# A change to a kernel

A Trainium2 kernel in Tile for eight cores. Each change is traced through the code before it is run; then its result is given, and at the end why.

## The inputs

From the reference program:

~~~python
D_MODEL = 1024
BATCH = 1
SEQ = 512
DEPTH = 1
GRID_W = 64
CTX_LEN = 256
HEAD_DIM = 64
ROPE_THETA = 10000.0
NORM_EPS = 1e-6
Q_BLOCK = 128
DIFF_HEADS = 4
DIFF_V_DIM = 2 * HEAD_DIM
DIFF_WIDTH = DIFF_HEADS * DIFF_V_DIM
GQA_Q_HEADS = 8
GQA_KV_HEADS = 2
GQA_GROUP = GQA_Q_HEADS // GQA_KV_HEADS
GQA_WIDTH = GQA_Q_HEADS * HEAD_DIM
MIX_WIDTH = DIFF_WIDTH + GQA_WIDTH
GQA_KV_WIDTH = GQA_KV_HEADS * HEAD_DIM
IN_COLS = 3 * DIFF_WIDTH + GQA_WIDTH + 2 * GQA_KV_WIDTH
_IN_SPLITS = (DIFF_WIDTH, 2 * DIFF_WIDTH, 3 * DIFF_WIDTH,
              3 * DIFF_WIDTH + GQA_WIDTH, 3 * DIFF_WIDTH + GQA_WIDTH + GQA_KV_WIDTH)
PEER_HEADS = 8
PEER_N_KEYS = 128
PEER_N_EXPERTS = PEER_N_KEYS * PEER_N_KEYS
PEER_QUERY_DIM = 256
PEER_HALF = PEER_QUERY_DIM // 2
PEER_TOPK = 16
PEER_CHUNK = 128
kernel_name = "hymba_diffattn_gqa_peer_dit"
_drawn_inputs = setup_float32
def setup_float32(seed: int = 0) -> dict:
    key = jax.random.key(0)
    ks = jax.random.split(key, 24)
    D = D_MODEL
    nrm = lambda k, shape, s: jax.random.normal(k, shape, jnp.float32) * s
    return {
        "x": nrm(ks[0], (BATCH, SEQ, D), 1.0),
        "c": nrm(ks[1], (BATCH, D), 1.0),
        "ctx": nrm(ks[2], (BATCH, CTX_LEN, D), 1.0),
        "c_ctx": nrm(ks[3], (D,), 1.0),
        "w_mod": nrm(ks[4], (DEPTH, D, 6 * D), 0.5 * D ** -0.5),
        "b_mod": nrm(ks[5], (DEPTH, 6 * D), 0.01),
        "norm1_g": 1.0 + nrm(ks[6], (DEPTH, D), 0.02),
        "norm2_g": 1.0 + nrm(ks[7], (DEPTH, D), 0.02),
        "w_in": nrm(ks[8], (DEPTH, D, IN_COLS), D ** -0.5),
        "w_out": nrm(ks[9], (DEPTH, MIX_WIDTH, D), MIX_WIDTH ** -0.5),
        "diff_lq1": nrm(ks[10], (DEPTH, HEAD_DIM), 0.1),
        "diff_lk1": nrm(ks[11], (DEPTH, HEAD_DIM), 0.1),
        "diff_lq2": nrm(ks[12], (DEPTH, HEAD_DIM), 0.1),
        "diff_lk2": nrm(ks[13], (DEPTH, HEAD_DIM), 0.1),
        "diff_subln_g": 1.0 + nrm(ks[14], (DEPTH, DIFF_V_DIM), 0.02),
        "gqa_q_norm_g": 1.0 + nrm(ks[15], (DEPTH, HEAD_DIM), 0.02),
        "gqa_k_norm_g": 1.0 + nrm(ks[16], (DEPTH, HEAD_DIM), 0.02),
        "peer_wq": nrm(ks[17], (DEPTH, D, PEER_HEADS * PEER_QUERY_DIM), D ** -0.5),
        "peer_subkeys": nrm(ks[18], (DEPTH, PEER_HEADS, 2, PEER_N_KEYS, PEER_HALF), PEER_HALF ** -0.5),
        "peer_u": nrm(ks[19], (DEPTH, PEER_N_EXPERTS, D), D ** -0.5),
        "peer_v": nrm(ks[20], (DEPTH, PEER_N_EXPERTS, D), (PEER_HEADS * PEER_TOPK) ** -0.5),
        "final_norm_g": 1.0 + nrm(ks[21], (D,), 0.02),
    }
def setup_float32(seed=0):
    import zlib
    import numpy as np
    out = dict(_drawn_inputs(seed))
    spreads = {}
    factors = {'b_mod': 5.908,
     'norm1_g': 8.0,
     'norm2_g': 8.0,
     'diff_lq1': 8.0,
     'diff_lq2': 4.989,
     'diff_subln_g': 8.0,
     'gqa_q_norm_g': 8.0,
     'gqa_k_norm_g': 8.0,
     'peer_wq': 3.715,
     'peer_subkeys': 3.704,
     'peer_u': 4.157,
     'peer_v': 3.704,
     'final_norm_g': 2.743}
    for name, (base, spread) in spreads.items():
        noise = np.random.default_rng([zlib.crc32(name.encode()), seed]).standard_normal(out[name].shape)
        drawn = base * np.exp(spread * noise) if base else spread * noise
        out[name] = __import__('jax').numpy.asarray(drawn.astype(out[name].dtype))
    for name, factor in factors.items():
        out[name] = (out[name] * factor).astype(out[name].dtype)
    return out
def setup_inputs():
    return {k: jnp.asarray(v).astype(jnp.bfloat16) for k, v in setup_float32(0).items()}
~~~

## The kernel

This version passes the check below. Parts that the changes do not touch are left out, as marked.

~~~python
import contextlib
import math
import ml_dtypes
import numpy as np
import concourse.bass as bass
from concourse import mybir
BF = mybir.dt.bfloat16
F16 = mybir.dt.float16
F32 = mybir.dt.float32
U32 = mybir.dt.uint32
I32 = mybir.dt.int32
AF = mybir.ActivationFunctionType
OP = mybir.AluOpType
AX = mybir.AxisListType
EPS = 1e-6
LIMIT = 172032
KEEP = ("x1T", "h2", "gfr", "qT", "wq")
def input_shard_spec():
    eight = ("core_a", "core_b", "hbm")
    return {
        "peer_wq": (None, None, eight),
        "peer_subkeys": (None, eight, None, None, None),
        "peer_u": (None, eight, None),
        "peer_v": (None, eight, None),
    }
# ... lines 26 to 29 left out
    rows, cols = n // 64, n % 64
# ... lines 31 to 41 left out
def kernel(tc, ins, outs):
    nc = tc.nc
    V, S, P, T, SY = nc.vector, nc.scalar, nc.gpsimd, nc.tensor, nc.sync
# ... lines 45 to 55 left out
    iota = np.tile(np.arange(128, dtype=np.float32), (128, 1))
    iota16 = np.tile(np.repeat(np.arange(16, dtype=np.float32), 16), (128, 1))
# ... lines 58 to 62 left out
    with contextlib.ExitStack() as st:
        cp = st.enter_context(tc.sbuf_pool(name="cp", bufs=1))
        fx = st.enter_context(tc.sbuf_pool(name="fx", bufs=1))
        wk = st.enter_context(tc.sbuf_pool(name="wk", bufs=2))
        ps = st.enter_context(tc.psum_pool(name="ps", bufs=1))
        def bank(shape, dt, name, tag="b"):
            return ps.tile(shape, dt, name=name, tag=tag, bufs=2)
        def bank2(name):
            return ps.tile([128, 1024], F32, name=name, tag="s2", bufs=2)
        held, freed = [], []
        def big(shape, dt, name):
            size = -(-int(np.prod(shape[1:])) * mybir.dt.size(dt) // 32) * 32
            if size <= 600 or name in KEEP:
                return fx.tile(shape, dt, name=name)
            spots = {0, LIMIT - size} | {b for _, b, _ in held} | {a - size for a, _, _ in held if a >= size}
            spots |= {e for pair in freed for e in pair}
            best = None
            for lo in spots:
                hi = lo + size
                if hi > LIMIT or any(a < hi and lo < b for a, b, _ in held):
                    continue
                age = max([n + 1 for n, (a, b) in enumerate(freed) if a < hi and lo < b], default=0)
                key = (age, lo if size > 2100 else -lo, lo)
                if best is None or key < best:
                    best = key
            assert best is not None, (name, size, sorted(held))
            lo = best[2]
            held.append((lo, lo + size, name))
            return cp.tile(shape, dt, name=name, offset=lo)
        def done(*names):
            for n in names:
                for h in [x for x in held if x[2] == n]:
                    held.remove(h)
                    freed.append(h[:2])
        mod1 = big([128, 8, 4], F32, "mod1")
        mod2 = big([128, 8, 4], F32, "mod2")
        oR = big([128, 768], F16, "oR")
        hT = big([128, 8, 512], F16, "hT")
        cr = [big([128, 3, 16], BF, f"cr{q}") for q in range(4)]
        Gr = [big([128, 8, 256], BF, f"Gr{q}") for q in range(4)]
        pr = [[big([128, 512], BF, f"pr{q}{h}") for h in range(2)] for q in range(4)]
        yr = [big([128, 1024], BF, f"yr{q}") for q in range(4)]
        shared = [mod1[:], mod2[:], oR[:], hT[:]] + [t[:] for t in cr + Gr + sum(pr, []) + yr]
        cc = st.enter_context(tc.collective(replica_groups=[list(range(8))], shared_outs=shared, sems=24))
        sem = list(cc.sems)
        def send(dst, src, i, **kw):
            inc = cc.remote_dma_broadcast_einops(dst, src, remote_sem=sem[i], **kw)
            cc.wait_inc(sem[i], inc, acquire=[dst])
        ms = tc.manual_schedule()
        ms.__enter__()
        S.preload_act_table_set("natural_log_exp_and_others")
        pid = SY.partition_id()
        rows = big([81, 128], BF, "rows")
        S.dma_start(out=rows[0:8, :], in_=ins["c"][0].rearrange("(k p) -> k p", p=128))
        S.dma_start(out=rows[8:16, :], in_=ins["c_ctx"][:].rearrange("(k p) -> k p", p=128))
        bcst_t = big([128, 1536], BF, "bcst_t")
        SY.dma_start(out=bcst_t[:, 0:128], in_=bcst_d[:, 0:128])
# ... lines 120 to 123 left out
        for i in range(2):
            SY.dma_start(out=xn[1 + i][:], in_=ins["x"][0].rearrange("(q p) d -> p q d", p=128)[:, 2 * i : 2 * i + 2, :])
        SY.dma_start(out=rows[16:64, :], in_=ins["b_mod"][0].rearrange("(k p) -> k p", p=128))
        SY.dma_start(out=rows[64:72, :], in_=ins["norm1_g"][0].rearrange("(k p) -> k p", p=128))
        idb = bcst_t[:, 0:128]
        iofx = bcst_t[:, 128:384].rearrange("p (a k) -> p a k", a=16)
        rselb = bcst_t[:, 384:1408].rearrange("p (g f) -> p g f", g=8)
# ... lines 131 to 134 left out
        QL = big([128, 4, 2, 128], F16, "QL")
        P.memset(QL[:], 0.0)
        def rsqrt_mean(dst, src, n):
            S.activation(dst, src, AF.Ln, scale=1.0 / n, bias=epst[: dst.shape[0], :])
            S.activation(dst, dst, AF.Exp, scale=-0.5)
        rp = bank([128, 16], BF, "rp")
        T.transpose(rp[:], rows[0:16, :], idb[0:16, 0:16])
        cols = big([128, 81], F32, "cols")
# ... lines 143 to 148 left out
        CV = big([128, 8, 2, 2], F16, "CV")
# ... lines 150 to 168 left out
        idh = big([128, 128], F16, "idh")
# ... lines 170 to 200 left out
        idf = cst_t[:, 0:128]
# ... lines 202 to 207 left out
        def sq(q):
            junk = wk.tile([128, 1024], BF, name="junk", bufs=1)
            S.activation(junk[:], xn[q // 2][:, q % 2, :], AF.Square, accum_out=ss[:, q : q + 1])
        def xtrans(q, copy=V.tensor_copy):
            xp = bank([128, 8, 128], BF, "xp", tag="u")
            for k in range(8):
                T.transpose(xp[:, k, :], xn[q // 2][:, q % 2, k * 128 : (k + 1) * 128], idb)
            copy(xT[:, :, q * 128 : (q + 1) * 128], xp[:])
# ... lines 216 to 225 left out
        A = big([128, 8, 2], F32, "A")
        AH = big([128, 8, 2], F32, "AH")
        AL = big([128, 8, 2], F32, "AL")
        B = big([128, 8, 2], F32, "B")
        SH = big([128, 8, 2, 2], F16, "SH")
# ... lines 231 to 240 left out
        FH = [big([128, 8, 128], F16, f"FH{i}") for i in range(3)]
        FL = [big([128, 8, 128], F16, f"FL{i}") for i in range(3)]
        FV = [big([128, 8, 192], F16, f"FV{i}") for i in range(2)]
        def fold(i, c0, w, late=False):
            for k in range(8):
                V.tensor_scalar_mul(FH[i][:, k, :], wi[:, k, c0 : c0 + 128], AH[:, k, w : w + 1])
            for k in range(0, 8, 2):
                V.tensor_scalar_mul(FL[i][:, k, :], wi[:, k, c0 : c0 + 128], AL[:, k, w : w + 1])
            if not late:
                fold_odd(i, c0, w)
        def fold_odd(i, c0, w):
            for k in range(1, 8, 2):
                S.activation(FL[i][:, k, :], wi[:, k, c0 : c0 + 128], AF.Copy, scale=AL[:, k, w : w + 1])
# ... lines 254 to 262 left out
        def shift(c0, c1):
            for k in range(8):
                T.matmul(shp[:, c0:c1], lhsT=SH[:, k, :, :].rearrange("p w h -> p (w h)"), rhs=wi[:, k, c0:c1], start=(k == 0), stop=(k == 7))
            S.copy(shw[:, 0, c0:c1], shp[:, c0:c1])
            V.tensor_sub(shw[:, 1, c0:c1], shp[:, c0:c1], shw[:, 0, c0:c1])
        def spread(dst, parts):
            for w, c0, c1, o in parts:
                for a in range(2):
                    T.matmul(dst[:, o : o + c1 - c0], lhsT=selt[:, w * 128 : (w + 1) * 128], rhs=shw[:, a, c0:c1], start=(a == 0), stop=(a == 1))
        CT = big([128, 2, 4, 2, 64], F32, "CT")
        ST = big([128, 2, 4, 2, 64], F32, "ST")
# ... lines 274 to 287 left out
        for w in range(2):
            P.tensor_mul(FV[w][:], wi[:, :, 256:448], A[:, :, w].unsqueeze(2).to_broadcast([128, 8, 192]))
        done("xn0", "xn1", "xn2", "rope")
        Y = big([128, 2, 4, 2, 64], F32, "Y")
        Yc = big([128, 2, 2, 64], F32, "Yc")
        VV = big([128, 6, 192], F16, "VV")
        ssg = big([128, 10], F32, "ssg")
        rsg = big([128, 10], F32, "rsg")
        Z = big([128, 2, 4, 2, 64], F32, "Z")
        t2 = big([128, 2, 4, 2, 64], F32, "t2")
        sqc = big([128, 2, 64], F32, "sqc")
        QH = big([128, 4, 2, 2, 64], F16, "QH")
        KN = big([128, 6, 2, 2, 64], F16, "KN")
        KT = [big([128, 768], F16, f"KT{hd}") for hd in range(2)]
        QHT = [big([128, 2, 512], F16, f"QT{hd}") for hd in range(2)]
        PK, PQ, PV = [None] * 2, [None] * 2, [None] * 3
        def project(dst, q, parts):
            for n_, W_ in enumerate(parts):
                for k in range(8):
                    T.matmul(dst, lhsT=xT[:, k, q * 128 : (q + 1) * 128], rhs=W_[:, k, :],
                             start=(n_ == 0 and k == 0), stop=(n_ == len(parts) - 1 and k == 7))
        fh = lambda t: t.rearrange("p h d -> p (h d)")
        def split_k(sl, Zk):
            S.copy(KN[:, sl, :, 0, :], Zk)
            V.tensor_sub(KN[:, sl, :, 1, :], Zk, KN[:, sl, :, 0, :])
        def trans_k(lo, n, copy):
            kp = bank([128, 2, n * 128], F16, "kp", tag="u")
            for hd in range(2):
                for j in range(n):
                    T.transpose(kp[:, hd, j * 128 : (j + 1) * 128], KN[:, lo + j, hd, :, :].rearrange("p a d -> p (a d)"), idh[:])
            for hd in range(2):
                copy(KT[hd][:, lo * 128 : (lo + n) * 128], kp[:, hd, :])
        def split_q(sl):
            zf = Z[:, 0, sl, :, :].rearrange("p q h d -> p (q h) d")
            qh = QH[:, sl, :, :, :].rearrange("p q h a d -> p (q h) a d")
            S.copy(qh, zf.unsqueeze(2).to_broadcast([128, zf.shape[1], 2, 64]))
            V.tensor_sub(QL[:, sl, :, 0:64], Z[:, 0, sl, :, :], QH[:, sl, :, 0, :])
        def trans_q(a):
            for hd in range(2):
                qp = bank([128, 2, 256], F16, "qp", tag="u")
                for j in range(2):
                    T.transpose(qp[:, 0, j * 128 : (j + 1) * 128], QH[:, 2 * a + j, hd, :, :].rearrange("p a d -> p (a d)"), idh[:])
                    T.transpose(qp[:, 1, j * 128 : (j + 1) * 128], QL[:, 2 * a + j, hd, :], idh[:])
                (S.copy if hd == 0 else V.tensor_copy)(QHT[hd][:, :, a * 256 : (a + 1) * 256], qp[:])
        def rope_views(g, j):
            sl = slice(2 * j, 2 * j + 2)
            f = lambda t: t[:, g, sl, :, :].rearrange("p q h d -> p (q h d)")
            hv = lambda t: f(t).rearrange("p (a h i) -> p a h i", h=2, i=16)
            return sl, f, hv
        def rope_swap(g, j, o, eng=V):
            sl, f, hv = rope_views(g, j)
            sqx = wk.tile([128, 2, 64], F32, name="sqx", bufs=2)
            S.activation(sqx[:], Y[:, g, sl, 1, :], AF.Square)
            eng.tensor_mul(hv(t2)[:, :, 0, :], hv(Y)[:, :, 1, :], hv(ST)[:, :, 0, :])
            V.tensor_mul(hv(t2)[:, :, 1, :], hv(Y)[:, :, 0, :], hv(ST)[:, :, 1, :])
            V.tensor_reduce(ssg[:, o : o + 2], sqx[:], axis=AX.X, op=OP.add)
        def rope_sum(g, j):
            sl, f, hv = rope_views(g, j)
            V.tensor_mul(f(Z), f(Y), f(CT))
            V.tensor_add(f(Z), f(Z), f(t2))
        def rope_norm(g, j, o):
            Zg = Z[:, g, 2 * j : 2 * j + 2, 1, :]
            V.tensor_mul(Zg, Zg, rsg[:, o : o + 2].unsqueeze(2).to_broadcast([128, 2, 64]))
        def rs_norm(o, n):
            rsqrt_mean(rsg[:, o : o + n], ssg[:, o : o + n], 64)
        def evac(g, j):
            src, off = (PK[j], shb_k[:, 0, :]) if g else (PQ[j], shb_v[:, 0:128])
            (PK if g else PQ)[j] = None
            for i in range(2):
                q = 2 * j + i
                V.scalar_tensor_tensor(fh(Y[:, g, q, :, :]), src[:, i * 128 : (i + 1) * 128], rs[:, 2 + q : 3 + q], off, op0=OP.mult, op1=OP.add)
        def project_v(t):
            if PV[t // 2] is None:
                PV[t // 2] = bank([128, 384], F32, "pv", tag="s2" if t // 2 == 2 else "b")
            project(PV[t // 2][:, (t % 2) * 192 : (t % 2 + 1) * 192], t, (FV[1 if t < 2 else 0],))
        def evac_v(t):
            o = 320 if t < 2 else 128
            V.scalar_tensor_tensor(VV[:, t, :], PV[t // 2][:, (t % 2) * 192 : (t % 2 + 1) * 192], rs[:, t : t + 1],
                                   shb_v[:, o : o + 192], op0=OP.mult, op1=OP.add)
            if t % 2:
                PV[t // 2] = None
        def mod2_part(mps2, j):
            for k in range(8):
                for h in range(2):
                    T.matmul(mps2[:, j : j + 1], lhsT=wm2[:, k, j * 128 : (j + 1) * 128], rhs=CV[:, k, h, 0:1],
                             start=(k == 0 and h == 0), stop=(k == 7 and h == 1))
        shift(0, 128)
        PKc = bank([128, 256], F32, "pkc", tag="s2")
        for q in range(2):
            project(PKc[:, q * 128 : (q + 1) * 128], q, (FH[1], FL[1]))
        PK[0] = bank([128, 256], F32, "pk0", tag="s2")
        project(PK[0][:, 0:128], 2, (FH[0], FL[0]))
        sk = bank([128, 256], F32, "sk")
# ... lines 381 to 401 left out
        spread(sv, ((0, 128, 448, 0), (1, 256, 448, 320)))
        rope_sum(1, 0)
        rope_norm(1, 0, 4)
        for j in range(2):
            V.scalar_tensor_tensor(Yc[:, j, 1, :], Yc[:, j, 1, :], rsg[:, 6 + j : 7 + j], gkf[:, 0, 1, :], op0=OP.mult, op1=OP.mult)
        evac(1, 1)
        split_k(slice(0, 2), Yc[:])
        split_k(slice(2, 4), Z[:, 1, 0:2, :, :])
        rope_swap(1, 1, 8)
        rs_norm(8, 2)
        S.copy(shb_v[:], sv[:])
        del sv, sk
        rope_sum(1, 1)
        PQ[0] = bank([128, 256], F32, "pq0", tag="u")
        for q in range(2):
            project(PQ[0][:, q * 128 : (q + 1) * 128], 2 + q, (FH[2], FL[2]))
        rope_norm(1, 1, 8)
        split_k(slice(4, 6), Z[:, 1, 2:4, :, :])
        evac(0, 0)
        rope_swap(0, 0, 0)
        rs_norm(0, 2)
        trans_k(0, 4, V.tensor_copy)
        PQ[1] = bank([128, 256], F32, "pq1", tag="s2")
        for q in range(2):
            project(PQ[1][:, q * 128 : (q + 1) * 128], 4 + q, (FH[2], FL[2]))
        trans_k(4, 2, S.copy)
        for t in (4, 5, 0, 1):
            project_v(t)
        rope_sum(0, 0)
        rope_norm(0, 0, 0)
        split_q(slice(0, 2))
        for t in (4, 5):
            evac_v(t)
        trans_q(0)
        evac(0, 1)
        done("FH0", "FH1", "FH2", "FL0", "FL1", "FL2")
        osb = big([128, 4, 192], F16, "osb")
        pts = [big([128, 768], F16, f"pt{i}") for i in range(4)]
        pTs = [big([128, 768], F16, f"pT{i}") for i in range(3)]
        st_ = {}
        def score(u):
            hd, q = u % 2, u // 2
            sp = bank2("sp")
            for a in range(2):
                lq = QHT[hd][:, a, q * 128 : (q + 1) * 128]
                T.matmul(sp[:, 0:512], lhsT=lq, rhs=KT[hd][:, 0:512], start=(a == 0), stop=(a == 1))
                T.matmul(sp[:, 512:768], lhsT=lq, rhs=KT[hd][:, 512:768], start=(a == 0), stop=(a == 1))
            nm = wk.tile([128, 1], F32, name="nm", bufs=4)
            V.tensor_reduce(nm[:], sp[:, 0:768], axis=AX.X, op=OP.max, negate=True)
            sm = wk.tile([128, 1], F32, name="sm", bufs=4)
            S.activation(pts[u % 4][:], sp[:, 0:768], AF.Exp, bias=nm[:], accum_out=sm[:])
            st_[u] = sm
        def ptrans(u):
            pt, pT = pts[u % 4], pTs[u % 3]
            pp = bank([128, 768], F16, "pp", tag="u")
            for kt in range(6):
                T.transpose(pp[:, kt * 128 : (kt + 1) * 128], pt[:, kt * 128 : (kt + 1) * 128], idh[:])
            (S.copy if u in (1, 3, 5) else V.tensor_copy)(pT[:], pp[:])
            V.reciprocal(st_[u][:], st_[u][:])
        def values(u):
            hd, q = u % 2, u // 2
            c0, c1 = (0, 128) if hd == 0 else (128, 192)
            op_ = bank([128, 128], F32, "op_")
            for kt in range(6):
                T.matmul(op_[:, 0 : c1 - c0], lhsT=pTs[u % 3][:, kt * 128 : (kt + 1) * 128], rhs=VV[:, kt, c0:c1], start=(kt == 0), stop=(kt == 5))
            S.activation(osb[:, q, c0:c1], op_[:, 0 : c1 - c0], AF.Copy, scale=st_[u][:])
        def prepare():
            rp3 = bank([128, 81], BF, "rp3")
            T.transpose(rp3[:], rows[0:81, :], idb[0:81, 0:81])
            V.tensor_copy(cols[:, 72:81], rp3[:, 72:81])
            n2 = cols[:, 72:80]
            sub = cols[:, 80:81]
            lpr = big([128, 2, 64], F32, "lpr")
            lv = lamv[:].rearrange("p (a b) d -> p a b d", b=2)
            V.tensor_mul(lpr[:], lv[:, :, 0, :], lv[:, :, 1, :])
            ls = big([128, 2], F32, "ls")
            V.tensor_reduce(ls[:], lpr[:], axis=AX.X, op=OP.add)
            S.activation(ls[:], ls[:], AF.Exp)
            nlam = big([128, 1], F32, "nlam")
            lam_init = 0.8 - 0.6 * math.exp(0.0)
            V.tensor_sub(nlam[:], ls[:, 1:2], ls[:, 0:1])
            V.tensor_scalar_add(nlam[:], nlam[:], -lam_init)
            subg = big([128, 1], F32, "subg")
            V.tensor_scalar_mul(subg[:], sub, 1.0 - lam_init)
            xoT = big([128, 8, 64], BF, "xoT")
            xop = bank([128, 8, 64], BF, "xop")
            for k in range(8):
                T.transpose(xop[:, k, :], xo[:, k * 128 : (k + 1) * 128], idb[0:64, 0:64])
            S.copy(xoT[:], xop[:])
            skT = big([128, 2, 128], BF, "skT")
            skp = bank([128, 2, 128], BF, "skp")
            for a in range(2):
                T.transpose(skp[:, a, :], skn[:, a, :], idb)
            S.copy(skT[:], skp[:])
            fgp = bank([128, 8], BF, "fgp")
            T.transpose(fgp[:], fgr[:], idb[0:8, 0:8])
            fgc = big([128, 8], F32, "fgc")
            V.tensor_copy(fgc[:], fgp[:])
            return n2, nlam, subg, xoT, skT, fgc
        score(0)
        score(1)
        for t in range(2, 4):
            project_v(t)
        rope_swap(0, 1, 2)
        for t in range(2):
            evac_v(t)
        score(2)
        ptrans(0)
        for t in range(2, 4):
            evac_v(t)
        rs_norm(2, 2)
        rope_sum(0, 1)
        rope_norm(0, 1, 2)
        done("xT", "wi", "shw", "selt", "FV0", "FV1")
        score(3)
        split_q(slice(2, 4))
        ptrans(1)
        values(0)
        trans_q(1)
        for u in range(4, 8):
            score(u)
            ptrans(u - 2)
            values(u - 3)
        for u in (6, 7):
            ptrans(u)
            values(u - 1)
        values(7)
        send(oR[:], osb[:].rearrange("p q d -> p (q d)"), 2, rearrange="R (S p) f -> S (R p) f")
        done("KN", "QH", "QL", "KT0", "KT1", "QT0", "QT1", "VV", "pt0", "pt1", "pt2", "pt3", "pT0", "pT1", "pT2")
        done("CT", "ST", "Y", "Yc", "Z", "t2", "sqc", "gkf", "shb_k", "shb_v", "wm2")
        u_src = ins["peer_u"][0].rearrange("(i p) d -> p i d", p=128)
        uT, uns = [], []
        def u_load(c, after=None):
            uT.append(big([128, 8, 256], BF, f"uT{c}"))
            uns.append(big([128, 2, 1024], BF, f"un{c}"))
            if after is not None:
                P.tensor_copy(uns[c][:, 0, 0:1], after)
            SY.dma_start(out=uns[c][:], in_=u_src[:, c * 2 : c * 2 + 2, :])
        def u_trans(i, eng, tag="u"):
            up = bank([128, 8, 128], BF, "up", tag=tag)
            for k in range(8):
                T.transpose(up[:, k, :], uns[i // 2][:, i % 2, k * 128 : (k + 1) * 128], idb)
            eng(uT[i // 2][:, :, (i % 2) * 128 : (i % 2 + 1) * 128], up[:])
            if i % 2 == 1:
                done(f"un{i // 2}")
        for c in range(4):
            u_load(c)
        n2, nlam, subg, xoT, skT, fgc = prepare()
        mps2 = bank([128, 4], F32, "mps2")
        for j in range(4):
            mod2_part(mps2, j)
        mine2 = big([128, 4], F32, "mine2")
        V.tensor_copy(mine2[:], mps2[:])
        send(mod2[:], mine2[:], 1, repeat="R p f -> S p R f")
        del mps2
        iox = big([128, 128, 16], BF, "iox")
        P.tensor_copy(iox[:], bcst_t[:, 1408:1536].unsqueeze(2).to_broadcast([128, 128, 16]))
        ebase = big([128, 16], F32, "ebase")
        P.memset(ebase[:], math.e)
        oRv = oR[:].rearrange("p (q d) -> p q d", q=4)
        dp = bank([128, 4, 128], F16, "dp")
        gp = bank([128, 4, 64], F32, "gp")
        idv = idh[:].rearrange("p (r s t) -> p r s t", r=4, s=2)
        for q in range(4):
            T.transpose(dp[:, q, :], oRv[:, q, 0:128], idh[:])
        for s in range(2):
            for q in range(4):
                T.matmul(gp[s * 64 : (s + 1) * 64, q, :], lhsT=oRv[:, q, 128:192], rhs=idv[:, :, s, :], start=True, stop=True)
        dpv = dp[:].rearrange("p q (h s t) -> p q h s t", h=4, s=2)
        OT = big([128, 2, 4, 4, 16], F16, "OT")
        od = big([128, 16, 16], F32, "od")
        dpv = dp[:].rearrange("p q (h s t) -> p (q h) s t", h=4, s=2)
        nl1 = big([128, 16, 16], F32, "nl1")
        V.tensor_scalar_mul(nl1[:], dpv[:, :, 1, :], nlam[:])
        V.tensor_add(od[:], nl1[:], dpv[:, :, 0, :])
        S.copy(OT[:, 1, :, :, :], gp[:].rearrange("p q (r t) -> p q r t", r=4))
        u_trans(0, S.copy)
        sqd = big([128, 256], BF, "sqd")
        odf = od[:].rearrange("p a t -> p (a t)")
        V.tensor_mul(sqd[:], odf, odf)
        dsp = bank([128, 256], F32, "dsp")
        T.matmul(dsp[:], lhsT=ones[:], rhs=sqd[:], start=True, stop=True)
        xps_ = bank([128, 8, 64], F32, "xps_")
        def out_proj(part):
            for dt in range(8):
                for h in range(4):
                    T.matmul(xps_[:, dt, :], lhsT=wo[:, part * 4 + h, dt * 128 : (dt + 1) * 128], rhs=OT[:, part, :, h, :],
                             start=(part == 1 and dt == 0 and h == 0), stop=(part == 0 and dt == 7 and h == 3))
# ... lines 590 to 593 left out
        rsqrt_mean(rsd[:], dsp[:], 128)
        V.scalar_tensor_tensor(OT[:, 0, :, :, :].rearrange("p q h t -> p (q h t)"), odf, subg[:],
                               rsd[:], op0=OP.mult, op1=OP.mult)
        out_proj(0)
        m2 = big([128, 32], F32, "m2")
        V.tensor_add(m2[:], mod2[:].rearrange("p r f -> p (r f)"), bm[:, 16:48])
        g1, B2, g2 = m2[:, 0:8], m2[:, 8:16], m2[:, 24:32]
        reps = [big([128, 16, 8], F32, f"rep{a}") for a in range(2)]
        for a, src in enumerate((g2, fgc[:])):
            P.tensor_copy(reps[a][:], src.unsqueeze(1).to_broadcast([128, 16, 8]))
        A2 = big([128, 8], F32, "A2")
        V.scalar_tensor_tensor(A2[:], m2[:, 16:24], 1.0, n2, op0=OP.add, op1=OP.mult)
        x1T = big([128, 8, 64], F32, "x1T")
        sq1 = big([128, 8, 64], BF, "sq1")
        xa = big([128, 8, 64], F32, "xa")
        xst = big([128, 4, 16, 8], F32, "xst")
        halves = [slice(0, 4), slice(4, 8)]
        for hs in halves:
            V.tensor_mul(x1T[:, hs, :], xps_[:, hs, :], g1[:, hs].unsqueeze(2).to_broadcast([128, 4, 64]))
            V.tensor_add(x1T[:, hs, :], x1T[:, hs, :], xoT[:, hs, :])
            S.activation(sq1[:, hs, :], x1T[:, hs, :], AF.Square)
        P.tensor_copy(xst[:], x1T[:].rearrange("p g (q t) -> p q t g", q=4))
        V.tensor_mul(xa[:], x1T[:], A2[:].unsqueeze(2).to_broadcast([128, 8, 64]))
        s1p = bank([128, 64], F32, "s1p")
        for k in range(8):
            T.matmul(s1p[:], lhsT=ones[:], rhs=sq1[:, k, :], start=(k == 0), stop=(k == 7))
        rs2 = big([128, 64], F32, "rs2")
        rsqrt_mean(rs2[:], s1p[:], 1024)
        V.tensor_mul(xa[:], xa[:], rs2[:].unsqueeze(1).to_broadcast([128, 8, 64]))
        h2 = big([128, 8, 64], F16, "h2")
        V.tensor_add(h2[:], xa[:], B2.unsqueeze(2).to_broadcast([128, 8, 64]))
        done("wo", "osb", "xoT", "OT", "nl1", "od", "sqd", "rsd", "sq1", "xa", "xo")
        send(hT[:], h2[:].rearrange("p k t -> p (k t)"), 3, repeat="R p f -> S p R f")
        act = big([128, 4, 16, 128], BF, "act")
        for i in range(1, 10):
            u_trans(i, S.copy if i % 2 == 1 else V.tensor_copy, ("u", "s2")[i // 2 % 2])
        x1g = big([128, 4, 128], F32, "x1g")
        xpg = bank([128, 4, 128], F32, "xpg")
        for q in range(4):
            T.transpose(xpg[:, q, :], xst[:, q, :, :].rearrange("p t g -> p (t g)"), idf)
        V.tensor_copy(x1g[:], xpg[:])
        gfr = big([128, 2, 128], F32, "gfr")
        gfp = bank([128, 2, 128], F32, "gfp")
        for a in range(2):
            T.transpose(gfp[:, a, :], reps[a][:].rearrange("p t g -> p (t g)"), idf)
        V.tensor_copy(gfr[:], gfp[:])
        def hk(k):
            return hT[:, :, k * 64 : (k + 1) * 64]
        qT = big([128, 2, 4, 8, 16], F16, "qT")
        for a in range(2):
            qp_ = bank([128, 8, 4, 16], F32, "qp_")
            for k in range(8):
                T.matmul(qp_[:], lhsT=wq[:, k, a * 128 : (a + 1) * 128], rhs=hk(k), start=(k == 0), stop=(k == 7))
            (S.copy if a else V.tensor_copy)(qT[:, a, :, :, :].rearrange("p q r t -> p r q t"), qp_[:])
        scs, parts = {}, {}
        def route_scores(q):
            sc = bank([128, 2, 128], F32, "sc")
            for a in range(2):
                T.matmul(sc[:, a, :], lhsT=qT[:, a, q, :, :].rearrange("p r t -> p (r t)"), rhs=skT[:, a, :], start=True, stop=True)
            scs[q] = sc
        def route_top(q):
            sc = scs[q]
            v16 = wk.tile([128, 2, 16], F32, name="v16")
            ix = wk.tile([128, 2, 16], U32, name="ix")
            w1 = wk.tile([128, 2, 128], F32, name="w1", bufs=1)
            both = range(2)
            for a in both:
                V.max(v16[:, a, 0:8], sc[:, a, :])
            for a in both:
                V.match_replace(w1[:, a, :], in_to_replace=v16[:, a, 0:8], in_values=sc[:, a, :], imm_value=-3e38)
            for a in both:
                V.max_index(ix[:, a, 0:8], v16[:, a, 0:8], sc[:, a, :])
            for a in both:
                V.max(v16[:, a, 8:16], w1[:, a, :])
            for a in both:
                V.max_index(ix[:, a, 8:16], v16[:, a, 8:16], w1[:, a, :])
            ixf = wk.tile([128, 2, 16], BF, name="ixf")
            V.tensor_copy(ixf[:], ix[:])
            cand = wk.tile([128, 16, 16], F32, name="cand")
            V.tensor_tensor(cand[:], v16[:, 0, :].unsqueeze(2).to_broadcast([128, 16, 16]),
                            v16[:, 1, :].unsqueeze(1).to_broadcast([128, 16, 16]), op=OP.add)
            cf = cand[:].rearrange("p a b -> p (a b)")
            best = wk.tile([128, 16], F32, name="best")
            pos = wk.tile([128, 16], U32, name="pos")
            w2 = wk.tile([128, 256], F32, name="w2")
            V.max(best[:, 0:8], cf)
            V.max_index(pos[:, 0:8], best[:, 0:8], cf)
            V.match_replace(w2[:], in_to_replace=best[:, 0:8], in_values=cf, imm_value=-3e38)
            V.max(best[:, 8:16], w2[:])
            V.max_index(pos[:, 8:16], best[:, 8:16], w2[:])
            ex = wk.tile([128, 16], F32, name="ex")
            zs = wk.tile([128, 1], F32, name="zs")
            V.tensor_scalar(ex[:], best[:], best[:, 0:1], None, op0=OP.subtract)
            P.tensor_tensor(ex[:], ebase[:], ex[:], op=OP.pow)
            ab = wk.tile([128, 2, 16], U32, name="ab")
            V.tensor_scalar(ab[:, 0, :], pos[:], 4, None, op0=OP.logical_shift_right)
            V.tensor_scalar(ab[:, 1, :], pos[:], 15, None, op0=OP.bitwise_and)
            abf = wk.tile([128, 2, 16], BF, name="abf")
            V.tensor_copy(abf[:], ab[:])
            ct = wk.tile([128, 3, 16], BF, name="ct")
            eq = wk.tile([128, 2, 16, 16], BF, name="eq")
            V.tensor_tensor(eq[:], abf[:].unsqueeze(2).to_broadcast([128, 2, 16, 16]),
                            iofx.unsqueeze(1).to_broadcast([128, 2, 16, 16]), op=OP.is_equal)
            V.tensor_mul(eq[:], eq[:], ixf[:].unsqueeze(3).to_broadcast([128, 2, 16, 16]))
            with nc.allow_low_precision("key indices below 128 are exact in bf16"):
                V.tensor_reduce(ct[:, 0:2, :], eq[:].rearrange("p c a k -> p c k a"), axis=AX.X, op=OP.add)
            parts[q] = ct, ex, zs
        def route_gate(q):
            ct, ex, zs = parts[q]
            V.tensor_reduce(zs[:], ex[:], axis=AX.X, op=OP.add)
            V.reciprocal(zs[:], zs[:])
            V.tensor_scalar_mul(ct[:, 2, :], ex[:], zs[:])
        def route_send(q):
            ct = parts[q][0]
            tp = bank([16, 3, 128], BF, "tp")
            for a in range(3):
                T.transpose(tp[:, a, :], ct[:, a, :], idb)
            cto = wk.tile([16, 3, 128], BF, name="cto", bufs=4)
            V.tensor_copy(cto[:], tp[:])
            send(cr[q][:], cto[:], 4 + q, rearrange="R k c (S t) -> S (R k) c t")
        hot = {}
        def one_hot(q):
            At = big([128, 128, 16], BF, f"At{q}")
            Bt = big([128, 128, 16], BF, f"Bt{q}")
            bc = lambda c: cr[q][:, c, :].unsqueeze(1).to_broadcast([128, 128, 16])
            V.tensor_tensor(Bt[:], iox[:], bc(1), op=OP.is_equal)
            V.tensor_tensor(At[:], iox[:], bc(0), op=OP.is_equal)
            hot[q] = At, Bt, big([128, 8, 16, 16], BF, f"Gs{q}")
        def one_hot_gate(q):
            At = hot[q][0]
            V.tensor_tensor(At[:], At[:], cr[q][:, 2, :].unsqueeze(1).to_broadcast([128, 128, 16]), op=OP.mult)
        def gates(q, part, n):
            At, Bt, Gs = hot[q]
            for g in range(part * n, part * n + n, n):
                gps = bank2("gps")[:].rearrange("p (t f) -> p t f", t=8) if n == 8 else bank([128, 4, 128], F32, "gps4", tag="u")[:]
                for t in range(n):
                    T.matmul(gps[:, t, :], lhsT=Bt[:, :, g + t], rhs=At[:, :, g + t], start=True, stop=True)
                S.copy(Gs[:, :, :, g : g + n].rearrange("p s i t -> p t (s i)"), gps)
            if part == 16 // n - 1:
                send(Gr[q][:], Gs[:].rearrange("p s i t -> p s (i t)"), 8 + q, rearrange="R p S f -> S p R f")
                done(f"At{q}", f"Bt{q}", f"Gs{q}")
        vt = []
        v_src = ins["peer_v"][0].rearrange("(i p) d -> p i d", p=128)
        def expert_in(i):
            ap_ = bank([128, 8, 4, 16], F32, "ap_", tag="u")
            for k in range(8):
                T.matmul(ap_[:], lhsT=uT[i // 2][:, k, (i % 2) * 128 : (i % 2 + 1) * 128], rhs=hk(k), start=(k == 0), stop=(k == 7))
            S.activation(act[:, :, i, :].rearrange("p q (r t) -> p r q t", t=16), ap_[:], AF.Gelu)
            if i % 2 == 0:
                t = big([128, 2, 1024], BF, f"vt{i // 2}")
                S.copy(t[:, 0, 0:1], act[:, 0, i, 0:1])
                SY.dma_start(out=t[:], in_=v_src[:, i : i + 2, :])
                vt.append(t)
            else:
                done(f"uT{i // 2}")
        Ws = {}
        def weigh(q, lo, hi):
            if lo == 0:
                Ws[q] = big([128, 16, 128], BF, f"W{q}")
            V.tensor_mul(Ws[q][:, lo:hi, :].rearrange("p i (r t) -> p i r t", t=16),
                         act[:, q, lo:hi, :].rearrange("p i (r t) -> p i r t", t=16),
                         Gr[q][:].rearrange("p r (i t) -> p i r t", t=16)[:, lo:hi])
        route_scores(0)
        route_scores(1)
        route_top(0)
        route_gate(0)
        for i in range(16):
            if i < 6:
                u_trans(10 + i, S.copy, "s2")
            expert_in(i)
            if i == 3:
                route_send(0)
                route_top(1)
                one_hot(0)
                route_gate(1)
                one_hot_gate(0)
            if i == 7:
# ... lines 771 to 791 left out
        def finish_sum(q):
            rp_ = bank([128, 128], F32, "rp_")
            for g in range(8):
                T.matmul(rp_[:], lhsT=rselb[:, g, :], rhs=pr[q][g // 4][:, g % 4 * 128 : (g % 4 + 1) * 128], start=(g == 0), stop=(g == 7))
            y = wk.tile([128, 128], F32, name="y")
            V.tensor_mul(y[:], rp_[:], gfr[:, 0, :])
            V.tensor_add(y[:], y[:], x1g[:, q, :])
            ysq = wk.tile([128, 128], F32, name="ysq")
            ys = wk.tile([128, 1], F32, name="ys")
            S.activation(ysq[:], y[:], AF.Square, accum_out=ys[:])
            ysum[q] = y, ys
        def finish_norm(q):
            y, ys = ysum[q]
            yp = bank([128, 1], F32, "yp")
            T.matmul(yp[:], lhsT=blk8, rhs=ys[:], start=True, stop=True)
            yr_s = wk.tile([128, 1], F32, name="yr_s")
            rsqrt_mean(yr_s[:], yp[:], 1024)
            yo = wk.tile([128, 128], BF, name="yo")
            V.scalar_tensor_tensor(yo[:], y[:], yr_s[:], gfr[:, 1, :], op0=OP.mult, op1=OP.mult)
            send(yr[q][:], yo[:], 20 + q, repeat="R (p g) f -> S (R p) (g f)", sizes={"g": 8})
            SY.dma_start(out=out[0, q * 128 : (q + 1) * 128, :], in_=yr[q][:])
        for q in range(4):
            for h in range(2):
                n = 2 * q + h
                vp = bank([128, 512], F32, "vp", tag="s2")
                pb = wk.tile([128, 512], BF, name="pb", bufs=4)
# ... lines 818 to 839 left out
~~~

## The check

Each version is built for the chip and then run in the instruction-level simulator with its race detector on. The run must end, and the outputs must be finite and agree with the reference within bounds. A version can fail by a data race, a semaphore race, a deadlock, NaN or inf, wrong values, a read of memory that it has not written, or a refusal by the build. The simulator fills memory that was never written with NaN and refuses most reads of bytes that still belong to an earlier tile. Tile gives a tile its slot at its first write; tiles of one tag take their slots in the order in which the code first writes them, while other ready work may be reordered; a deadlock over slots is found when the kernel is built.

## Change 1, to the kernel above

~~~diff
--- before.py
+++ after.py
@@ -97,13 +97,13 @@
         mod1 = big([128, 8, 4], F32, "mod1")
         mod2 = big([128, 8, 4], F32, "mod2")
         oR = big([128, 768], F16, "oR")
-        hT = big([128, 8, 512], F16, "hT")
+        hT = [big([128, 8, 256], F16, f"hT{i}") for i in range(2)]
         cr = [big([128, 3, 16], BF, f"cr{q}") for q in range(4)]
         Gr = [big([128, 8, 256], BF, f"Gr{q}") for q in range(4)]
         pr = [[big([128, 512], BF, f"pr{q}{h}") for h in range(2)] for q in range(4)]
         yr = [big([128, 1024], BF, f"yr{q}") for q in range(4)]
-        shared = [mod1[:], mod2[:], oR[:], hT[:]] + [t[:] for t in cr + Gr + sum(pr, []) + yr]
-        cc = st.enter_context(tc.collective(replica_groups=[list(range(8))], shared_outs=shared, sems=24))
+        shared = [mod1[:], mod2[:], oR[:], hT[0][:], hT[1][:]] + [t[:] for t in cr + Gr + sum(pr, []) + yr]
+        cc = st.enter_context(tc.collective(replica_groups=[list(range(8))], shared_outs=shared, sems=25))
         sem = list(cc.sems)
         def send(dst, src, i, **kw):
             inc = cc.remote_dma_broadcast_einops(dst, src, remote_sem=sem[i], **kw)
@@ -317,18 +317,24 @@
                     T.transpose(kp[:, hd, j * 128 : (j + 1) * 128], KN[:, lo + j, hd, :, :].rearrange("p a d -> p (a d)"), idh[:])
             for hd in range(2):
                 copy(KT[hd][:, lo * 128 : (lo + n) * 128], kp[:, hd, :])
-        def split_q(sl):
+        def split_q_hi(sl):
             zf = Z[:, 0, sl, :, :].rearrange("p q h d -> p (q h) d")
             qh = QH[:, sl, :, :, :].rearrange("p q h a d -> p (q h) a d")
             S.copy(qh, zf.unsqueeze(2).to_broadcast([128, zf.shape[1], 2, 64]))
+        def split_q_lo(sl):
             V.tensor_sub(QL[:, sl, :, 0:64], Z[:, 0, sl, :, :], QH[:, sl, :, 0, :])
         def trans_q(a):
+            qps = []
             for hd in range(2):
                 qp = bank([128, 2, 256], F16, "qp", tag="u")
                 for j in range(2):
                     T.transpose(qp[:, 0, j * 128 : (j + 1) * 128], QH[:, 2 * a + j, hd, :, :].rearrange("p a d -> p (a d)"), idh[:])
                     T.transpose(qp[:, 1, j * 128 : (j + 1) * 128], QL[:, 2 * a + j, hd, :], idh[:])
-                (S.copy if hd == 0 else V.tensor_copy)(QHT[hd][:, :, a * 256 : (a + 1) * 256], qp[:])
+                qps.append(qp)
+            return qps
+        def evac_q(a, qps):
+            for hd in range(2):
+                (S.copy if hd == 0 else V.tensor_copy)(QHT[hd][:, :, a * 256 : (a + 1) * 256], qps[hd][:])
         def rope_views(g, j):
             sl = slice(2 * j, 2 * j + 2)
             f = lambda t: t[:, g, sl, :, :].rearrange("p q h d -> p (q h d)")
@@ -341,10 +347,15 @@
             eng.tensor_mul(hv(t2)[:, :, 0, :], hv(Y)[:, :, 1, :], hv(ST)[:, :, 0, :])
             V.tensor_mul(hv(t2)[:, :, 1, :], hv(Y)[:, :, 0, :], hv(ST)[:, :, 1, :])
             V.tensor_reduce(ssg[:, o : o + 2], sqx[:], axis=AX.X, op=OP.add)
-        def rope_sum(g, j):
+        def rope_mul(g, j):
             sl, f, hv = rope_views(g, j)
             V.tensor_mul(f(Z), f(Y), f(CT))
+        def rope_add(g, j):
+            sl, f, hv = rope_views(g, j)
             V.tensor_add(f(Z), f(Z), f(t2))
+        def rope_sum(g, j):
+            rope_mul(g, j)
+            rope_add(g, j)
         def rope_norm(g, j, o):
             Zg = Z[:, g, 2 * j : 2 * j + 2, 1, :]
             V.tensor_mul(Zg, Zg, rsg[:, o : o + 2].unsqueeze(2).to_broadcast([128, 2, 64]))
@@ -429,34 +440,42 @@
             project_v(t)
         rope_sum(0, 0)
         rope_norm(0, 0, 0)
-        split_q(slice(0, 2))
+        split_q_hi(slice(0, 2))
+        evac(0, 1)
+        split_q_lo(slice(0, 2))
         for t in (4, 5):
             evac_v(t)
-        trans_q(0)
-        evac(0, 1)
+        qps = trans_q(0)
+        evac_q(0, qps)
+        rope_swap(0, 1, 2)
+        rs_norm(2, 2)
+        rope_mul(0, 1)
         done("FH0", "FH1", "FH2", "FL0", "FL1", "FL2")
         osb = big([128, 4, 192], F16, "osb")
         pts = [big([128, 768], F16, f"pt{i}") for i in range(4)]
         pTs = [big([128, 768], F16, f"pT{i}") for i in range(3)]
         st_ = {}
+        sps, pps = {}, {}
         def score(u):
             hd, q = u % 2, u // 2
-            sp = bank2("sp")
+            sp = sps[u] = bank2("sp")
             for a in range(2):
                 lq = QHT[hd][:, a, q * 128 : (q + 1) * 128]
                 T.matmul(sp[:, 0:512], lhsT=lq, rhs=KT[hd][:, 0:512], start=(a == 0), stop=(a == 1))
                 T.matmul(sp[:, 512:768], lhsT=lq, rhs=KT[hd][:, 512:768], start=(a == 0), stop=(a == 1))
+        def soft(u):
+            sp = sps.pop(u)
             nm = wk.tile([128, 1], F32, name="nm", bufs=4)
             V.tensor_reduce(nm[:], sp[:, 0:768], axis=AX.X, op=OP.max, negate=True)
-            sm = wk.tile([128, 1], F32, name="sm", bufs=4)
+            sm = wk.tile([128, 1], F32, name="sm", bufs=6)
             S.activation(pts[u % 4][:], sp[:, 0:768], AF.Exp, bias=nm[:], accum_out=sm[:])
             st_[u] = sm
         def ptrans(u):
-            pt, pT = pts[u % 4], pTs[u % 3]
-            pp = bank([128, 768], F16, "pp", tag="u")
+            pp = pps[u] = bank([128, 768], F16, "pp", tag="u")
             for kt in range(6):
-                T.transpose(pp[:, kt * 128 : (kt + 1) * 128], pt[:, kt * 128 : (kt + 1) * 128], idh[:])
-            (S.copy if u in (1, 3, 5) else V.tensor_copy)(pT[:], pp[:])
+                T.transpose(pp[:, kt * 128 : (kt + 1) * 128], pts[u % 4][:, kt * 128 : (kt + 1) * 128], idh[:])
+        def pcopy(u):
+            (S.copy if u in (2, 5) else V.tensor_copy)(pTs[u % 3][:], pps.pop(u)[:])
             V.reciprocal(st_[u][:], st_[u][:])
         def values(u):
             hd, q = u % 2, u // 2
@@ -465,12 +484,8 @@
             for kt in range(6):
                 T.matmul(op_[:, 0 : c1 - c0], lhsT=pTs[u % 3][:, kt * 128 : (kt + 1) * 128], rhs=VV[:, kt, c0:c1], start=(kt == 0), stop=(kt == 5))
             S.activation(osb[:, q, c0:c1], op_[:, 0 : c1 - c0], AF.Copy, scale=st_[u][:])
-        def prepare():
-            rp3 = bank([128, 81], BF, "rp3")
-            T.transpose(rp3[:], rows[0:81, :], idb[0:81, 0:81])
-            V.tensor_copy(cols[:, 72:81], rp3[:, 72:81])
-            n2 = cols[:, 72:80]
-            sub = cols[:, 80:81]
+        lam_init = 0.8 - 0.6 * math.exp(0.0)
+        def lam():
             lpr = big([128, 2, 64], F32, "lpr")
             lv = lamv[:].rearrange("p (a b) d -> p a b d", b=2)
             V.tensor_mul(lpr[:], lv[:, :, 0, :], lv[:, :, 1, :])
@@ -478,9 +493,15 @@
             V.tensor_reduce(ls[:], lpr[:], axis=AX.X, op=OP.add)
             S.activation(ls[:], ls[:], AF.Exp)
             nlam = big([128, 1], F32, "nlam")
-            lam_init = 0.8 - 0.6 * math.exp(0.0)
             V.tensor_sub(nlam[:], ls[:, 1:2], ls[:, 0:1])
             V.tensor_scalar_add(nlam[:], nlam[:], -lam_init)
+            return nlam
+        def prepare():
+            rp3 = bank([128, 81], BF, "rp3")
+            T.transpose(rp3[:], rows[0:81, :], idb[0:81, 0:81])
+            V.tensor_copy(cols[:, 72:81], rp3[:, 72:81])
+            n2 = cols[:, 72:80]
+            sub = cols[:, 80:81]
             subg = big([128, 1], F32, "subg")
             V.tensor_scalar_mul(subg[:], sub, 1.0 - lam_init)
             xoT = big([128, 8, 64], BF, "xoT")
@@ -497,36 +518,57 @@
             T.transpose(fgp[:], fgr[:], idb[0:8, 0:8])
             fgc = big([128, 8], F32, "fgc")
             V.tensor_copy(fgc[:], fgp[:])
-            return n2, nlam, subg, xoT, skT, fgc
+            return n2, subg, xoT, skT, fgc
         score(0)
         score(1)
-        for t in range(2, 4):
-            project_v(t)
-        rope_swap(0, 1, 2)
-        for t in range(2):
+        soft(0)
+        project_v(2)
+        project_v(3)
+        rope_add(0, 1)
+        rope_norm(0, 1, 2)
+        split_q_hi(slice(2, 4))
+        soft(1)
+        evac_v(0)
+        split_q_lo(slice(2, 4))
+        score(2)
+        soft(2)
+        ptrans(0)
+        pcopy(0)
+        qps = trans_q(1)
+        evac_q(1, qps)
+        for t in range(1, 4):
             evac_v(t)
-        score(2)
-        ptrans(0)
-        for t in range(2, 4):
-            evac_v(t)
-        rs_norm(2, 2)
-        rope_sum(0, 1)
-        rope_norm(0, 1, 2)
+        del qps
         done("xT", "wi", "shw", "selt", "FV0", "FV1")
         score(3)
-        split_q(slice(2, 4))
+        soft(3)
         ptrans(1)
-        values(0)
-        trans_q(1)
+        pcopy(1)
         for u in range(4, 8):
             score(u)
+            soft(u)
+            values(u - 4)
             ptrans(u - 2)
-            values(u - 3)
-        for u in (6, 7):
-            ptrans(u)
-            values(u - 1)
+            pcopy(u - 2)
+        nlam = lam()
+        values(4)
+        ptrans(6)
+        pcopy(6)
+        values(5)
+        mps2 = bank([128, 4], F32, "mps2", tag="s2")
+        mod2_part(mps2, 0)
+        ptrans(7)
+        pcopy(7)
+        values(6)
+        mod2_part(mps2, 1)
         values(7)
         send(oR[:], osb[:].rearrange("p q d -> p (q d)"), 2, rearrange="R (S p) f -> S (R p) f")
+        for j in (2, 3):
+            mod2_part(mps2, j)
+        mine2 = big([128, 4], F32, "mine2")
+        V.tensor_copy(mine2[:], mps2[:])
+        send(mod2[:], mine2[:], 1, repeat="R p f -> S p R f")
+        del mps2
         done("KN", "QH", "QL", "KT0", "KT1", "QT0", "QT1", "VV", "pt0", "pt1", "pt2", "pt3", "pT0", "pT1", "pT2")
         done("CT", "ST", "Y", "Yc", "Z", "t2", "sqc", "gkf", "shb_k", "shb_v", "wm2")
         u_src = ins["peer_u"][0].rearrange("(i p) d -> p i d", p=128)
@@ -546,14 +588,9 @@
                 done(f"un{i // 2}")
         for c in range(4):
             u_load(c)
-        n2, nlam, subg, xoT, skT, fgc = prepare()
-        mps2 = bank([128, 4], F32, "mps2")
-        for j in range(4):
-            mod2_part(mps2, j)
-        mine2 = big([128, 4], F32, "mine2")
-        V.tensor_copy(mine2[:], mps2[:])
-        send(mod2[:], mine2[:], 1, repeat="R p f -> S p R f")
-        del mps2
+        n2, subg, xoT, skT, fgc = prepare()
+        u_trans(0, V.tensor_copy)
+        u_trans(1, S.copy)
         iox = big([128, 128, 16], BF, "iox")
         P.tensor_copy(iox[:], bcst_t[:, 1408:1536].unsqueeze(2).to_broadcast([128, 128, 16]))
         ebase = big([128, 16], F32, "ebase")
@@ -575,7 +612,7 @@
         V.tensor_scalar_mul(nl1[:], dpv[:, :, 1, :], nlam[:])
         V.tensor_add(od[:], nl1[:], dpv[:, :, 0, :])
         S.copy(OT[:, 1, :, :, :], gp[:].rearrange("p q (r t) -> p q r t", r=4))
-        u_trans(0, S.copy)
+        u_trans(2, S.copy)
         sqd = big([128, 256], BF, "sqd")
         odf = od[:].rearrange("p a t -> p (a t)")
         V.tensor_mul(sqd[:], odf, odf)
@@ -619,26 +656,17 @@
             T.matmul(s1p[:], lhsT=ones[:], rhs=sq1[:, k, :], start=(k == 0), stop=(k == 7))
         rs2 = big([128, 64], F32, "rs2")
         rsqrt_mean(rs2[:], s1p[:], 1024)
-        V.tensor_mul(xa[:], xa[:], rs2[:].unsqueeze(1).to_broadcast([128, 8, 64]))
         h2 = big([128, 8, 64], F16, "h2")
-        V.tensor_add(h2[:], xa[:], B2.unsqueeze(2).to_broadcast([128, 8, 64]))
+        for i, hs in enumerate(halves):
+            V.tensor_mul(xa[:, hs, :], xa[:, hs, :], rs2[:].unsqueeze(1).to_broadcast([128, 4, 64]))
+            V.tensor_add(h2[:, hs, :], xa[:, hs, :], B2[:, hs].unsqueeze(2).to_broadcast([128, 4, 64]))
+            send(hT[i][:], h2[:, hs, :].rearrange("p k t -> p (k t)"), (3, 24)[i], repeat="R p f -> S p R f")
         done("wo", "osb", "xoT", "OT", "nl1", "od", "sqd", "rsd", "sq1", "xa", "xo")
-        send(hT[:], h2[:].rearrange("p k t -> p (k t)"), 3, repeat="R p f -> S p R f")
         act = big([128, 4, 16, 128], BF, "act")
-        for i in range(1, 10):
+        for i in range(3, 10):
             u_trans(i, S.copy if i % 2 == 1 else V.tensor_copy, ("u", "s2")[i // 2 % 2])
-        x1g = big([128, 4, 128], F32, "x1g")
-        xpg = bank([128, 4, 128], F32, "xpg")
-        for q in range(4):
-            T.transpose(xpg[:, q, :], xst[:, q, :, :].rearrange("p t g -> p (t g)"), idf)
-        V.tensor_copy(x1g[:], xpg[:])
-        gfr = big([128, 2, 128], F32, "gfr")
-        gfp = bank([128, 2, 128], F32, "gfp")
-        for a in range(2):
-            T.transpose(gfp[:, a, :], reps[a][:].rearrange("p t g -> p (t g)"), idf)
-        V.tensor_copy(gfr[:], gfp[:])
         def hk(k):
-            return hT[:, :, k * 64 : (k + 1) * 64]
+            return hT[k // 4][:, :, k % 4 * 64 : (k % 4 + 1) * 64]
         qT = big([128, 2, 4, 8, 16], F16, "qT")
         for a in range(2):
             qp_ = bank([128, 8, 4, 16], F32, "qp_")
@@ -753,14 +781,26 @@
             V.tensor_mul(Ws[q][:, lo:hi, :].rearrange("p i (r t) -> p i r t", t=16),
                          act[:, q, lo:hi, :].rearrange("p i (r t) -> p i r t", t=16),
                          Gr[q][:].rearrange("p r (i t) -> p i r t", t=16)[:, lo:hi])
+        u_trans(10, S.copy, "s2")
         route_scores(0)
         route_scores(1)
         route_top(0)
         route_gate(0)
         for i in range(16):
-            if i < 6:
-                u_trans(10 + i, S.copy, "s2")
+            if i < 5:
+                u_trans(11 + i, S.copy, "s2")
             expert_in(i)
+            if i == 1:
+                x1g = big([128, 4, 128], F32, "x1g")
+                xpg = bank([128, 4, 128], F32, "xpg", tag="s2")
+                for q in range(4):
+                    T.transpose(xpg[:, q, :], xst[:, q, :, :].rearrange("p t g -> p (t g)"), idf)
+                S.copy(x1g[:], xpg[:])
+                gfr = big([128, 2, 128], F32, "gfr")
+                gfp = bank([128, 2, 128], F32, "gfp", tag="s2")
+                for a in range(2):
+                    T.transpose(gfp[:, a, :], reps[a][:].rearrange("p t g -> p (t g)"), idf)
+                S.copy(gfr[:], gfp[:])
             if i == 3:
                 route_send(0)
                 route_top(1)
~~~

### Trace

1. The hunks, in order.
- `hT` becomes two tiles `hT0`, `hT1` of [128, 8, 256] F16. `shared` lists both, and `sems` goes from 24 to 25.
- `split_q` is cut into `_hi` and `_lo`. `trans_q` returns its two `qp` tiles (tag "u"), and `evac_q` copies them. `rope_sum` is cut into `rope_mul` and `rope_add`.
- Group 1 of q: `evac(0, 1)`, `rope_swap`, `rs_norm(2, 2)` and `rope_mul(0, 1)` move ahead of the scores.
- `score` is split from `soft`, `ptrans` from `pcopy`; `sm` gets `bufs=6`. `lam` leaves `prepare`.
- The attention loop is reordered, with `values(u - 4)`. `mps2` moves to tag "s2" inside the attention tail, and its send follows the `oR` send.
- `u_trans` 0 to 2 move earlier. The `h2` tail is halved with two sends on semaphores 3 and 24.
- `x1g` and `gfr` move to `i == 1` of the expert loop, tag "s2", copied by `S.copy`. `u_trans(10)` moves ahead of routing.

2. Does the split `hT` hold the same numbers? The source `h2[:, hs, :].rearrange("p k t -> p (k t)")` has 4 × 64 = 256 elements, and `R p f -> S p R f` fills [p, 8, 256]. For k = 0, `hk` reads `hT[0][:, :, 0:64]`; for k = 5, `hT[1][:, :, 64:128]`, which is row 1 of the second half; for k = 7, `hT[1][:, :, 192:256]`. The shape stays [128, 8, 64], so 512 moving columns as before. The two tiles take 4096 bytes each, together the old 8192. Each exceeds 2100, so each takes the lowest free address as the old tile did.

3. Do the semaphores collide? Visible indices are 1, 2, 3, 4–7, 8–11, 20–23 and 24. Index 24 is the last of 25 and no visible send uses it twice. The `pr` and `mod1` sends are partly left out; an index of 24 there would have been past the end of the old list of 24. Each half has its own semaphore, 3 or 24, and its own `wait_inc` with `acquire=[hT[i]]`, so neither increment can satisfy the other's wait.

4. Is half 0 sent before it is written? In trip i = 0, `V.tensor_add(h2[:, 0:4, :], ...)` precedes the send that reads those columns; trip 1 writes 4:8 only, disjoint from the first send's source. `xa` is scaled once per half. `B2[:, hs]` is four columns broadcast to [128, 4, 64]. Shapes agree.

5. Does a lifetime end too late under the new attention order? The release model comes first: `st_` keeps every `sm` handle and `parts` keeps every `ct`, beyond their `bufs`, in code that passes. So a held Python name does not hold a slot; the last access does. Holding `qps` past `ptrans(0)` is therefore harmless.

6. `sm`: `soft(u)` writes it, `pcopy(u)` inverts it, `values(u)` reads it last. In trip u = 4, `soft(4)` comes before `values(0)`. With four slots, the Exp of unit 4 would wait for an activation behind it on ScalarE. With six, sm4 and sm5 take fresh slots; sm6 needs sm0, last read by `values(0)` in trip 4; sm7 needs sm1, read in trip 5. `bufs=6` closes it.

7. `pts[u % 4]`: `soft(4)` overwrites pt0 after `ptrans(0)`; `soft(6)` overwrites pt2 after `ptrans(2)` of trip 4; `soft(7)` overwrites pt3 after `ptrans(3)` of trip 5. All readers precede.

8. `pTs[u % 3]`: trip 4 reads pT0 in `values(0)` and writes pT2 in `pcopy(2)`. Trip 5 reads pT1, then `pcopy(3)` writes pT0. Trip 6 reads pT2 and writes pT1. Trip 7 reads pT0 for unit 3 and writes pT2 for unit 5. The tail: `values(4)` reads pT1, `pcopy(6)` writes pT0, `values(5)` reads pT2, `pcopy(7)` writes pT1, then 6 and 7 read pT0 and pT1. Every unit reads its own data.

9. PSUM tag "s2" in order: pq1, the `pv` of t = 4, sp0, sp1, and so on. sp0 needs pq1, read by `evac(0, 1)`, which now stands ahead. sp1 needs that `pv`, read by `evac_v(4)` and `evac_v(5)`. sp2 needs `soft(0)`, issued before `score(2)`; sp3 needs `soft(1)`. `mps2` follows sp7 and takes sp6's slot after `soft(6)`. No wait points forward.

10. Tag "u": two kp, two qp, pp0, two qp, pp1 and on. `trans_q(1)` writes both qp before `evac_q`, which uses exactly two slots; pp0 is copied beforehand and qp1 earlier still. Tag "b": `PV[0]`, `PV[1]`, then `op_` of `values(0)`. All `evac_v` calls precede trip 4, so `VV` is whole there too.

11. Is q group 1 ready? `evac(0, 1)` writes `Y[:, 0, 2:4]`, then `rope_swap` writes t2 and ssg 2:4, then `rs_norm(2, 2)`, `rope_mul`, `rope_add`, `rope_norm`, `split_q_hi`, `split_q_lo`, `trans_q(1)`. `score(4)` is the first with q = 2 and comes after `evac_q(1, qps)`. Scores 0 to 3 use q = 0 and 1, from `evac_q(0, qps)`.

12. `mod2_part` interleaves with transposes and values, but those land in other tiles. In `mps2` columns run one group after another. The Trainium skill's PSUM page says `first_mm` clears written bits over the bank, not data; each column is finished before the next starts, so column 0 survives. `wm2` is freed by `done` only after all four parts.

13. `lam` reads `lamv` and allocates 512 bytes or less per tile, so all go to `fx`. `nlam` exists before its use in `nl1`. `lam_init` is defined before both `lam` and `prepare`.

14. `u_trans(0)` and `(1)` come after `u_load(0)`. `un0` is released by `i % 2 == 1` after both reads. `u_trans(10)` and `(11)` read `uns[5]`; loads 4 to 7 are in lines left out, yet the old loop shows none between `route_gate(0)` and `u_trans(10)`. The last is `11 + 4 = 15` at i = 4, ahead of `expert_in(15)`.

15. `xpg` (2 KiB) and `gfp` fit an "s2" slot, and ScalarE may read PSUM. `x1g` is first read in `finish_sum`, after the loop. `xst` and `reps` have no visible `done`. `x1g` takes 2048 bytes from `big` at a later point; that total cannot be formed from the printed lines. `wk` grows by two padded 32-byte slots.

16. Weighing: no fault appears in slots, indices, semaphores or operands. The riskiest new access is `soft(4)` allocating `sm` before `values(0)` has read its own; `bufs=6` closes it. The residue is address placement by `big` and the unseen lines. The forecast is that the version passes.

Verdict before the run: it passes the check (chance of passing: 88 in 100).

### Result

The version passed the check.

## Why change 1 passed

A near version deadlocked:

~~~text
concourse.bass_interp.DeadlockException: Deadlock detected!
Tile sm_871 (needed by I-872, InstActivation from kernel.py::471) is waiting for a slot of tag 'sm' (without tag= or offset=, a tile's tag is its name) of pool 'wk' (bufs=4); all of that tag's slots are held by sm_785, sm_809, sm_820, sm_853.
Tile sp_916 (needed by I-917, InstMatmult from kernel.py::464) is waiting for a slot of tag 's2' of pool 'ps' (bufs=2); all of that tag's slots are held by sp_864, sp_890.
If the tiles on a line above must be live at the same time, raise bufs= for their tag or give some of them another tag.
[cut]
~~~

From that version to this one:

~~~diff
--- before.py
+++ after.py
@@ -468,5 +468,5 @@
             nm = wk.tile([128, 1], F32, name="nm", bufs=4)
             V.tensor_reduce(nm[:], sp[:, 0:768], axis=AX.X, op=OP.max, negate=True)
-            sm = wk.tile([128, 1], F32, name="sm", bufs=4)
+            sm = wk.tile([128, 1], F32, name="sm", bufs=6)
             S.activation(pts[u % 4][:], sp[:, 0:768], AF.Exp, bias=nm[:], accum_out=sm[:])
             st_[u] = sm
~~~

The easiest place to break is `soft(4)`. Trip u = 4 runs `score(4)`, `soft(4)`, then `values(0)`. The Exp writes a new `sm` through `accum_out=sm[:]`; the last read of sm0 is `scale=st_[u][:]` in `values(0)`, a later ScalarE activation. With `bufs=6`, units 4 and 5 get unused slots. Unit 6 needs sm0, read in trip 4, and unit 7 needs sm1, read in trip 5, so no wait points forward.

With `bufs=4`, the message shows `sm_871`, needed by the activation `I-872`, waiting while `sm_785`, `sm_809`, `sm_820` and `sm_853` hold every slot: by issue order, units 0 to 3. `I-872` comes from line 471, which by the hunk above is the Exp; as the fifth `sm` it is that of unit 4, and the last reader of sm0, the activation of `values(0)`, stands behind it. `sp_916` then waits for a slot held by `sp_864` or `sp_890`, likely unit 6 behind units 4 and 5.

The rule comes from the message and the code: under `tc.manual_schedule()`, a tile must not wait for a slot whose last reader is issued behind its own writer on the same engine. The Trainium skill's PSUM page calls the ScalarE queue strict FIFO. In the earlier kernel `bufs=4` sufficed because `values(0)` preceded `score(4)`, and each trip ended with `values(u - 3)`.

On a chip. No chip run of this version is shown, and a pass in the simulator leaves that open.

The trace in hindsight. The forecast was right. Step 6 decided it: it named the wait that four slots would cause, Exp of unit 4 ahead of the reader of sm0, and the reuse of sm0 and sm1 by units 6 and 7 holds on recount. One item is false. Step 1 says "`evac(0, 1)`, `rope_swap`, `rs_norm(2, 2)` and `rope_mul(0, 1)` move ahead of the scores": `evac(0, 1)` already stood ahead of `score(0)`. The pT, pt and "s2" rotations in steps 7 to 9 recount correctly. Steps 3, 14 and 15 leaned on lines left out (the `mod1` and `pr` sends, loads 4 to 7, placement of `x1g`); the pass settles those doubts for the check.

To carry over. When a software-pipelined loop moves a tile's last reader behind the writer of a later unit on the same in-order engine, count the units whose readers are still to come and compare with `bufs`; here trip 4 has five `sm` values live.
